# A change to a kernel

A Trainium2 kernel in raw Bass for eight cores. Each change is traced through the code before it is run; then its result is given, and at the end why.

## The inputs

From the reference program:

~~~python
D_MODEL = 1024
BATCH = 8
SEQ = 4096
DEPTH = 4
DEC_BATCH = 8
DEC_SEQ = 64
PAST_LEN = 2048
CHUNK = 64
D_MIX = D_MODEL
D_CONV = D_MIX // 2
D_POOL = D_MIX - D_CONV
CONV_WIDTH = 31
POOL_WINDOWS = (2, 4, 8, 16)
N_POOL_GROUPS = len(POOL_WINDOWS)
POOL_GROUP = D_POOL // N_POOL_GROUPS
MAX_POOL = max(POOL_WINDOWS)
D_FF = 4 * D_MODEL
PLE_DIM = 256
EPS = 1e-6
kernel_name = "hybrid_conv_pool_stream_step"
def setup_inputs(seed: int = 0) -> dict:
    key = jax.random.key(seed)
    ks = jax.random.split(key, 24)
    f32 = jnp.float32
    nrm = lambda k, s, sc: (jax.random.normal(k, s, f32) * sc).astype(f32)
    return {
        "x_prompt": nrm(ks[0], (BATCH, SEQ, D_MODEL), 1.0),
        "x_sample": nrm(ks[1], (DEC_BATCH, DEC_SEQ, D_MODEL), 1.0),
        "p_prompt": nrm(ks[2], (DEPTH, BATCH, SEQ, PLE_DIM), 1.0),
        "p_sample": nrm(ks[3], (DEPTH, DEC_BATCH, DEC_SEQ, PLE_DIM), 1.0),
        "cache_conv": nrm(ks[4], (DEPTH, DEC_BATCH, CONV_WIDTH - 1, D_CONV), 1.0),
        "cache_pool": nrm(ks[5], (DEPTH, DEC_BATCH, MAX_POOL - 1, D_POOL), 1.0),
        "w_in": nrm(ks[6], (DEPTH, D_MODEL, 2 * D_CONV + D_POOL), D_MODEL ** -0.5),
        "conv_w": nrm(ks[7], (DEPTH, CONV_WIDTH, D_CONV), CONV_WIDTH ** -0.5),
        "conv_b": nrm(ks[8], (DEPTH, D_CONV), 0.02),
        "ln_g": 1.0 + nrm(ks[9], (DEPTH, D_CONV), 0.05),
        "ln_b": nrm(ks[10], (DEPTH, D_CONV), 0.02),
        "pool_w": nrm(ks[11], (DEPTH, N_POOL_GROUPS, POOL_GROUP, POOL_GROUP), POOL_GROUP ** -0.5),
        "pool_scale": 1.0 + nrm(ks[12], (DEPTH, D_POOL), 0.05),
        "w_out": nrm(ks[13], (DEPTH, D_MIX, D_MODEL), D_MIX ** -0.5),
        "g_mix": 1.0 + nrm(ks[14], (DEPTH, D_MODEL), 0.05),
        "g_ffn": 1.0 + nrm(ks[15], (DEPTH, D_MODEL), 0.05),
        "g_ple": 1.0 + nrm(ks[16], (DEPTH, D_MODEL), 0.05),
        "w_ff1": nrm(ks[17], (DEPTH, D_MODEL, D_FF), D_MODEL ** -0.5),
        "w_ff2": nrm(ks[18], (DEPTH, D_FF, D_MODEL), D_FF ** -0.5),
        "w_ple": nrm(ks[19], (DEPTH, PLE_DIM, D_MODEL), PLE_DIM ** -0.5),
        "w_gate": nrm(ks[20], (DEPTH, D_MODEL, D_MODEL), D_MODEL ** -0.5),
        "g_final": 1.0 + nrm(ks[21], (D_MODEL,), 0.05),
    }
~~~

## The kernel

This version passes the check below. Parts that the changes do not touch are left out, as marked.

~~~python
import collections
import contextlib
import itertools
import numpy as np
import concourse.bass as bass
import concourse.mybir as mybir
from concourse.bass_utils import run_bass_kernel_spmd
F32 = mybir.dt.float32
BF16 = mybir.dt.bfloat16
ALU = mybir.AluOpType
AF = mybir.ActivationFunctionType
AX = mybir.AxisListType
NCORES = 8
D = 1024
KD = D // 128
SEQ = 4096
DEC = 64
DEPTH = 4
# ... lines 19 to 22 left out
T = 512
NTILE = SEQ // T
UW = 2048
POOL_W = (2, 4, 8, 16)
P = 8
N = T // P
NS = DEC // P
NG = 32
CH = 16
NK = 5
NX = NK * P
SW = 8 * NX * CH
NV = 3 * KD + 4 * 3
C_GMIX, C_GFFN, C_GPLE, C_LG, C_LB, C_PS = 0, 8, 16, 24, 28, 32
C_GFIN = DEPTH * NV
NCOL = C_GFIN + KD
U_W, U_O, U_F1, U_F2, U_G, U_P, NU = 0, 6, 10, 26, 42, 46, 47
CV = ((0, 6), (6, 4), (10, 4), (14, 4), (18, 4), (22, 4), (26, 4), (30, 4), (34, 4), (38, 4), (42, 5))
NI = NTILE * DEPTH
ITEMS = [(t, l) for l in range(DEPTH) for t in range(NTILE)]
INDEX = {it: i for i, it in enumerate(ITEMS)}
FIRST = [min(i for i in range(NI) if ITEMS[i][1] == l) for l in range(DEPTH)]
LEAVES = [i + 2 >= NI or ITEMS[i + 2][0] != ITEMS[i][0] for i in range(NI)]
# ... lines 46 to 51 left out
CV_SLOT = {}
for l_ in range(1, DEPTH):
    for n_ in range(NCV):
        CV_SLOT[32 * (FIRST[l_ - 1] + 1) + n_ * 32 * (FIRST[l_] - FIRST[l_ - 1] - 2) // NCV] = (l_, n_)
class Plan:
    def __init__(self, kind):
        self.kind = kind
        self.sg, self.g, self.sy, self.xq, self.sm = 0, (3, 4), -1, (), 6
        self.w, self.c, self.ln, self.q, self.si, self.o, self.sf = (8, 9, 10), (11, 12, 14, 15), 16, 20, 21, (22, 23), 25
        if kind in ("first", "fresh", "result"):
            self.xq, self.sm = (5, 6, 7, 8), 9
            self.w, self.c, self.ln, self.q, self.si, self.o, self.sf = (11, 12, 13), (14, 15, 17, 18), 19, 23, 24, (25, 26), 28
        if kind == "result":
            self.sy, self.xq, self.sm = 6, (7, 8, 8, 9), 10
            self.w, self.c, self.ln, self.q, self.si, self.o, self.sf = (12, 13, 14), (15, 16, 18, 19), 20, 24, 25, (26, 27), 29
class Steps:
# ... lines 68 to 72 left out
    def at(self, l, name):
        if name in self.last:
            return len(self.names) * DEPTH + self.last.index(name) + 1
        return len(self.names) * l + self.names.index(name) + 1
# ... lines 77 to 84 left out
def plan_of(j):
    if j < 1:
        return Plan("first")
    if layer_of(j - 1) == DEPTH - 1:
        return Plan("result")
    return Plan("fresh" if LEAVES[j - 1] else "normal")
def x_loads(i):
    return sum(1 for k in range(i % 2, i + 1, 2) if k < 2 or LEAVES[k - 2])
def results(i):
    return sum(1 for k in range(i + 1) if ITEMS[k][1] == DEPTH - 1)
def sample_mix(j):
    return FIRST.index(j + 1) if j + 1 in FIRST else None
def sample_gate(j):
    return FIRST.index(j - 1) if j - 1 in FIRST else None
def sample_ff(j):
    return FIRST.index(j) if j in FIRST else None
def build_program():
    nc = bass.Bass("TRN2", target_bir_lowering=False)
    def din(name, shape):
        return nc.dram_tensor(name, list(shape), F32, kind="ExternalInput").ap()
    def dout(name, shape):
        return nc.dram_tensor(name, list(shape), F32, kind="ExternalOutput").ap()
    def dscratch(name, shape):
        return nc.dram_tensor(name, list(shape), BF16, kind="Internal").ap()
    xp = din("xp", [NTILE, KD, 128, T]); xs = din("xs", [128, KD * DEC])
    pp = din("pp", [DEPTH, NTILE, 2, 128, T]); psm = din("psm", [DEPTH, 2, 128, DEC])
    cc = din("cc", [DEPTH, 128, NG * 4]); cpl = din("cpl", [DEPTH, 128, 4 * P * 2])
    tabd = din("tabd", [128, NCOL]); cbd = din("cbd", [128, DEPTH * NG])
    wall = din("wall", [DEPTH, NU, 128, UW]); cw = din("cw", [DEPTH, 4, 128, 8 * NX])
    pwall = din("pwall", [DEPTH, 128, 512])
    yp = dout("yp", [NTILE, KD, 128, T]); ys = dout("ys", [128, KD * DEC])
# ... lines 116 to 119 left out
    xb = nc.dram_tensor("xb", [NTILE, KD, 128, T], F32, kind="Internal").ap()
    with contextlib.ExitStack() as st:
# ... lines 122 to 125 left out
        x = [sb("x%d" % s, [128, KD, T], F32) for s in range(2)]
        h = [sb("h%d" % s, [128, KD, T], BF16) for s in range(2)]
# ... lines 128 to 133 left out
        taps = sb("taps", [128, 8 * NX], F32); mask = sb("mask", [128, CH], F32)
        pt = sb("pt", [128, 2, T], BF16)
        c2 = sb("c2", [128, NG, 4 + N], BF16)
        cv = sb("cv", [128, 4, T], F32)
        cvg = cv.reshape([128, 8, 4, N])
        X = sb("X", [128, 4, T], F32)
        cb = X.bitcast(BF16).reshape([128, 8 * T])[:, 0:NG * (4 + N)].rearrange("p (q n) -> p q n", n=4 + N)
        cbm = cb.rearrange("p (b m) n -> p b m n", m=4)
        Xa = X.reshape([128, P, 4, N])
# ... lines 143 to 150 left out
        tab = sb("tab", [128, NCOL], F32); cbt = sb("cbt", [128, DEPTH * NG], F32)
# ... lines 152 to 157 left out
        xS = sb("xS", [128, KD, DEC], F32); hS = sb("hS", [128, KD, DEC], BF16)
        hidS = sb("hidS", [128, 32, DEC], BF16); sqS = sb("sqS", [128, KD, DEC], BF16)
        rS = sb("rS", [128, DEC], F32); tS = sb("tS", [128, KD, DEC], F32)
        hfS = hidS.bitcast(F32).reshape([128, 1024])
# ... lines 162 to 164 left out
        c2S = hidS.reshape([128, 2048])[:, 1664:2048].rearrange("p (g n) -> p g n", n=4 + NS)
        lqS = sqS.bitcast(F32).reshape([128, NG, NS])
        cS = tS.bitcast(BF16).reshape([128, 1024])[:, 512:896].rearrange("p (q n) -> p q n", n=4 + NS)
# ... lines 168 to 175 left out
        setup = sem("setup"); ready = sem("ready"); dset = sem("dset"); gset = sem("gset")
        cvd = [[sem("cvd%d_%d" % (a, g)) for g in range(len(CV))] for a in range(2)]
        tpl = sem("tpl"); dSm = sem("dSm"); cvp = [sem("cvp%d" % a) for a in range(2)]
# ... lines 179 to 184 left out
        xl = [[sem("xl%d%d" % (s, i)) for i in range(2)] for s in range(2)]
# ... lines 186 to 200 left out
        tp = Steps(sPE, "st_m ln q st_f st_g ple", ("st_y",))
# ... lines 202 to 205 left out
        def tcol(l, base, k):
            c = C_GFIN + k if l is None else l * NV + base + k
            return tab[:, c:c + 1]
        def tcols(l, base, n, w):
            c = C_GFIN if l is None else l * NV + base
            return tab[:, c:c + n].rearrange("p (k o) -> p k o", o=1).to_broadcast([128, n, w])
        def over(t2, n, w):
            return t2.rearrange("p (o n) -> p o n", o=1).to_broadcast([128, n, w])
# ... lines 214 to 219 left out
        def mx_base(j):
            return {-1: 0, 0: 10, NI: 20 + 14 * (NI - 2) + 4}.get(j, 20 + 14 * (j - 1))
# ... lines 222 to 228 left out
        for j in range(-1, NI + 1):
            if j >= 1:
                MX += [(j - 1, U_G + q, pG, 16 * (j - 1) + 4 * (q + 1)) for q in range(4)]
            if j + 1 < NI:
# ... lines 233 to 243 left out
        FF_AT = load_counts([n // 32 for n in range(32 * NI)], NF)
        MX_AT = load_counts([u[0] for u in MX], NM)
        SM_AT = [sum(1 for k in range(n % 2, n + 1, 2) if k // 4 not in FIRST) for n in range(4 * NI)]
        ONE_AT = load_counts(range(NI), 1)
        def stored(e, sems, n):
            e.wait_ge(sems[n % len(sems)], 16 * (n // len(sems) + 1))
        def copied(e, i, u):
            l = layer_of(i)
            if l and i == FIRST[l]:
# ... lines 253 to 264 left out
        def load_mx(e, n):
            i, u = MX[n][0:2]
            if n >= NM and MX[n - NM][0] == 0:
                stored(e, wmx, MX0.index(n - NM))
            if i == 1:
                stored(e, wmx, [MX[k][1] for k in MX0].index(u))
# ... lines 271 to 273 left out
        def load_sm(e, n):
            i, m = divmod(n, 4)
            l = layer_of(i)
            if (n - 2) // 4 in FIRST:
                matrix_stored(e, l, (n - 2) % 4)
            if i - 1 in FIRST:
# ... lines 280 to 283 left out
        def load_wpl(e, i):
# ... lines 285 to 287 left out
            if l and i == FIRST[l]:
# ... lines 289 to 295 left out
        def used_units(j, f):
            p = plan_of(j)
            used = []
            if j >= 1 and f in p.g:
                used += [mx_gate(j, 2 * p.g.index(f) + q) for q in range(2)]
            if j + 1 < NI and f in p.w:
                used += [mx_w(j, 2 * p.w.index(f) + q) for q in range(2)]
# ... lines 303 to 308 stand in the diff
                u = (U_F1 if f < 16 else U_F2 - 16) + f
                e.wait_ge(ffl[0][f % NF], 16 * FF_AT[f][1])
                e.dma_start(out=wb[0, u], in_=ffr[f % NF][:, :]).then_inc(wff[f % NF], 16)
            for n in used_units(j, f):
                if MX[n][0] == 0:
                    e.wait_ge(mxl[0][n % NM], 16 * MX_AT[n][1])
                    e.dma_start(out=wb[0, MX[n][1]], in_=mxr[n % NM][:, :]).then_inc(wmx[MX0.index(n) % NM], 16)
            if j + 1 in FIRST:
                l = layer_of(j + 1)
                for m in range(4):
# ... lines 319 to 328 stand in the diff
            if j == 1 and f == p.g[0]:
                e.wait_ge(pll[0], 16)
                e.dma_start(out=wb[0, U_P], in_=plw[:, :]).then_inc(wpe, 16)
        def loads(e, j, f, mine):
            p = plan_of(j)
            if 0 <= j < NI:
                n = 32 * j + f
                if n + NF < 32 * NI and mine((n + NF) // 32):
                    e.wait_ge(pF, 40 * j + 2 * f + 2 if f < 16 else 40 * j + 33 + (f - 16) // 2)
                    load_ff(e, n + NF)
            for n in used_units(j, f):
# ... lines 340 to 347 stand in the diff
            if j in FIRST and f == 2 and mine(j + 1):
                for m in range(2):
                    e.wait_ge(pC, 4 * j + 3 + m)
                    load_sm(e, 4 * (j + 1) + m)
            if 1 <= j < NI and f == p.g[1] + 1 and mine(j):
# ... lines 353 to 356 left out
            if j + 2 < NI and f == p.q and mine(j + 2):
# ... lines 358 to 361 left out
        def col2(w, k, mm):
            return w[:, k * 256 + mm * 128:k * 256 + mm * 128 + 128]
        def mixbank(j, q):
            return bkM[(44 * (j + 1) + q) % 3]
        def mixbank_free(e, j, q):
            jp, qp = divmod(44 * (j + 1) + q - 3, 44)
            jp -= 1
            if jp < -1 or (qp < 16 and jp < 1) or (qp >= 16 and jp + 1 >= NI):
# ... lines 370 to 372 left out
            elif qp < 24:
                e.wait_ge(dC if qp % 2 else aGl, 4 * (jp + 1) + (qp - 16) // 2 + 1)
            elif qp < 28:
                e.wait_ge(aU, 4 * (jp + 1) + qp - 24 + 1)
            elif qp < 32:
                e.wait_ge(dCv, 4 * (jp + 1) + qp - 28 + 1)
            elif qp < 36:
# ... lines 380 to 390 left out
        def pe(e):
# ... lines 392 to 394 left out
            def stat_s(l, kind):
                e.wait_ge(sACT, ta.at(l, "sq_" + kind))
                for k in range(KD):
                    inst = e.matmul(bkS[:, 0:DEC], lhsT=ones_d[:, :], rhs=sqS[:, k, :], start=k == 0, stop=k == KD - 1)
                tp.mark(inst, l, "st_" + kind)
            def ff1(j, f):
# ... lines 401 to 405 left out
                for mm in range(2):
                    o = 2 * f + mm
                    bk = bkF[(40 * j + o) % 3]
                    ffbank_free(e, 40 * j + o)
                    for k in range(KD):
                        if o == 0:
                            e.wait_ge(dH["f"], 8 * j + k + 1)
                        inst = e.matmul(bk[:, 0:T], lhsT=col2(w, k, mm), rhs=h[s][:, k, :], start=k == 0, stop=k == KD - 1)
                    if ls is not None:
                        if o == 0:
                            e.wait_ge(sDVE, td.at(ls, "h_f"))
                        elif o % 8 == 0:
                            e.wait_ge(sACT, ta.at(ls, "r%d" % (o // 8 - 1)))
                        oo = (o % 8) * DEC
                        for k in range(KD):
                            inst = e.matmul(bkS[:, oo:oo + DEC], lhsT=col2(w, k, mm), rhs=hS[:, k, :], start=k == 0, stop=k == KD - 1)
# ... lines 422 to 445 left out
            def gate(j, m):
# ... lines 447 to 449 left out
                q, mm = m // 2, m % 2
                n = mx_gate(j, q)
                w = mxr[n % NM]
                if mm == 0:
# ... lines 454 to 456 left out
                for k in range(KD):
                    if m == 0:
                        e.wait_ge(dH["g"], 8 * i + k + 1)
                    inst = e.matmul(bk[:, 0:T], lhsT=col2(w, k, mm), rhs=h[s][:, k, :], start=k == 0, stop=k == KD - 1)
                inst.then_inc(pG, 1)
                if ls is not None:
                    if m == 0:
                        e.wait_ge(sDVE, td.at(ls, "h_g"))
                    for k in range(KD):
                        e.matmul(bkS[:, m * DEC:(m + 1) * DEC], lhsT=col2(w, k, mm), rhs=hS[:, k, :], start=k == 0, stop=k == KD - 1)
# ... lines 467 to 471 left out
                for k in range(2):
                    inst = e.matmul(bk[:, 0:T], lhsT=plw[:, k * D + m * 128:k * D + (m + 1) * 128], rhs=pt[:, k, :],
                                    start=k == 0, stop=k == 1)
                inst.then_inc(pG, 1)
            def ple_s(l):
                e.wait_ge(spl, 16 * (l + 1))
                e.wait_ge(sACT, ta.at(l, "tt"))
                for m in range(KD):
# ... lines 480 to 483 left out
            def w_in(j, idx):
# ... lines 485 to 489 left out
                mm = idx % 2
                if mm == 0:
# ... lines 492 to 494 left out
                for k in range(KD):
                    if idx == 0:
                        e.wait_ge(dH["m"], 8 * i + k + 1)
                    inst = e.matmul(bk[:, 0:T], lhsT=col2(w, k, mm), rhs=h[s][:, k, :], start=k == 0, stop=k == KD - 1)
                if ls is not None:
                    if idx == 0:
                        e.wait_ge(sDVE, td.at(ls, "h_m"))
                    elif idx == 8:
                        e.wait_ge(sDVE, td.at(ls, "tl"))
                    oo = (idx % 2) * 256 + (idx // 2) * DEC if idx < 8 else (idx - 8) * DEC
                    for k in range(KD):
                        inst = e.matmul(bkS[:, oo:oo + DEC], lhsT=col2(w, k, mm), rhs=hS[:, k, :], start=k == 0, stop=k == KD - 1)
                inst.then_inc(pW, 1)
            def conv(j, m):
# ... lines 509 to 512 left out
                if i in FIRST:
                    e.wait_ge(dSm, 2 * (4 * layer_of(i) + m + 1))
# ... lines 515 to 520 left out
                for g in range(8):
                    for k in range(NK):
                        c0 = g * NX * CH + P * (NK - 1 - k) * CH
                        inst = e.matmul(bk[:, g * N:(g + 1) * N], lhsT=w[:, c0:c0 + 128], rhs=c2[:, 4 * g + m, k:k + N],
                                        start=k == 0, stop=k == NK - 1)
                if ls is not None:
# ... lines 527 to 529 left out
                    for g in range(8):
                        for k in range(NK):
                            c0 = g * NX * CH + P * (NK - 1 - k) * CH
# ... lines 533 to 536 left out
            def ln_stat(j):
# ... lines 538 to 545 left out
                inst.then_inc(pL, 1)
                if ls is not None:
                    e.wait_ge(sDVE, td.at(ls, "sc"))
# ... lines 549 to 565 stand in the diff
                                        start=True, stop=True)
                    tp.mark(inst, ls, "q")
            def w_out(j, m):
# ... lines 569 to 573 left out
                mm = m % 2
                if mm == 0:
# ... lines 576 to 580 left out
                for kk, k in enumerate((4, 5, 6, 7, 0, 1, 2, 3)):
                    if m == 0 and k < 4:
                        e.wait_ge(aSi, 4 * i + k + 1)
                    inst = e.matmul(bk[:, 0:T], lhsT=col2(w, k, mm), rhs=h[s][:, k, :], start=kk == 0, stop=kk == 7)
                if ls is not None:
# ... lines 586 to 588 left out
                    for kk, k in enumerate((4, 5, 6, 7, 0, 1, 2, 3)):
                        inst = e.matmul(bkS[:, m * DEC:(m + 1) * DEC], lhsT=col2(w, k, mm), rhs=hS[:, k, :], start=kk == 0, stop=kk == 7)
                inst.then_inc(pO, 1)
            e.wait_ge(ready, 2)
            for j in range(-1, NI + 1):
                p = plan_of(j)
                mix = j + 1 < NI
                for f in range(32):
                    if 0 <= j < NI:
# ... lines 598 to 601 left out
                    if j >= 1:
                        if f == p.sg:
                            e.wait_ge(aR["f"], 2 * min(j + 1, NI))
# ... lines 605 to 607 left out
                        if f in p.g:
                            for m in range(4):
                                gate(j, 4 * p.g.index(f) + m)
# ... lines 611 to 616 left out
                    if mix:
                        if f == p.sm:
                            if p.kind == "result":
# ... lines 620 to 623 left out
                        if f in p.w:
                            for q in range(4):
                                w_in(j, 4 * p.w.index(f) + q)
                        if f in p.c:
# ... lines 628 to 635 stand in the diff
                        if f == p.sf:
                            stat("f", j + 1, sq0[3])
                            if sample_mix(j) is not None:
                                stat_s(sample_mix(j), "f")
        def act(e):
            def square(kind, n, k, src):
                acc, sq = (acc1, sq1) if kind == "g" else (acc0, sq0)
                nb = len(sq)
                if k > nb:
                    e.wait_ge(gA[kind], 7 * n + k - nb)
                e.activation(out=acc[:, :] if k == 0 else sq[k % nb][:, :], in_=src, func=AF.Square).then_inc(aQ[kind], 1)
# ... lines 647 to 653 left out
                ta.mark(e.activation(out=sqS[:, :, :], in_=xS[:, :, :], func=AF.Square), l, "sq_" + kind)
            def root_s(l, kind):
                e.wait_ge(sPE, tp.at(l, "st_" + kind))
# ... lines 657 to 665 stand in the diff
                        g = o // 8
                        ta.mark(e.activation(out=hidS[:, 8 * g:8 * g + 8, :], in_=phases(bkS[:, 0:512], DEC), func=AF.Relu), ls, "r%d" % g)
            def gate(j, m):
# ... lines 669 to 673 left out
            def gate_square(j, k):
                i = j - 1
                if layer_of(i) < DEPTH - 1 and LEAVES[i]:
                    return
                e.wait_ge(dXG, 8 * i + k + 1)
                if layer_of(i) == DEPTH - 1:
# ... lines 680 to 685 stand in the diff
                if m == 3:
                    e.wait_ge(dC, 4 * i + 1)
                e.activation(out=tg[m % 3][:, :], in_=mixbank(j, 16 + 2 * m)[:, 0:T], func=AF.Tanh, scale=0.5).then_inc(aGl, 1)
            def halos(j):
# ... lines 690 to 695 left out
                if ti == 0:
                    z = zero.rearrange("p (a b) -> p a b", b=1)
                    e.activation(out=cb[:, :, 0:4], in_=z.to_broadcast([128, NG, 4]), func=AF.Copy).then_inc(aHc, 1)
                    e.activation(out=ub[:, :, :, 0:2], in_=zero.rearrange("p (a b c) -> p a b c", b=1, c=1).to_broadcast([128, 4, P, 2]),
# ... lines 700 to 723 left out
            def ln_square(j, m):
                i = j + 1
                e.wait_ge(dCv, 4 * i + m + 1)
# ... lines 727 to 732 stand in the diff
                e.wait_ge(dV, 2 * i + 2)
                e.activation(out=rs[:, :], in_=m2[:, :], func=AF.Ln).then_inc(aLr, 1)
                e.wait_ge(aLr, 2 * i + 1)
                e.activation(out=rs[:, :], in_=rs[:, :], func=AF.Exp, scale=-0.5).then_inc(aLr, 1)
            def ln_root_s(l):
                e.wait_ge(sPE, tp.at(l, "ln"))
# ... lines 739 to 755 left out
            def mix_s(l):
                i = FIRST[l]
# ... lines 758 to 765 left out
            def u_evict_s(l):
                e.wait_ge(pW, 12 * FIRST[l] + 12)
                ta.mark(e.activation(out=ubS[:, :, :, 2:2 + NS], in_=bkS[:, 0:256].rearrange("p (m a n) -> p m a n", m=4, n=NS),
                                     func=AF.Copy), l, "u")
                e.wait_ge(sACT, ta.at(l, "u"))
                if l:
# ... lines 772 to 778 stand in the diff
                for f in range(32):
                    if j >= 1 and f == 0:
# ... lines 781 to 787 stand in the diff
                            square_s(sample_gate(j), "g")
                    if 0 <= j < NI and f >= 18 and f % 2 == 0:
                        k = (f - 18) // 2
                        e.wait_ge(dF, 8 * j + k + 1)
                        square("g", j, k, x[j % 2][:, k, :])
                    if j >= 1:
# ... lines 794 to 817 left out
                        if f == p.sy:
                            root("y", results(j - 1) - 1)
                            if sample_gate(j) is not None:
# ... lines 821 to 830 stand in the diff
                            ls = sample_mix(j)
                            if ls is not None:
# ... lines 833 to 840 left out
                        if f in p.w:
                            q = p.w.index(f)
# ... lines 843 to 857 left out
                        if f in p.c:
                            ln_square(j, p.c.index(f))
# ... lines 860 to 864 left out
                                ta.mark(e.activation(out=lqS[:, :, :], in_=cvS[:, :, :], func=AF.Square), ls, "lq")
                        if f == p.ln:
# ... lines 867 to 874 stand in the diff
                                silu(j, m)
                            if sample_mix(j) is not None:
                                ls = sample_mix(j)
                                e.wait_ge(sxm, 128 * (ls + 1))
                                for m in range(4):
                                    ta.mark(e.activation(out=phases(hS[:, m, :], NS), in_=XS[:, :, m, :], func=AF.Silu, bias=tcol(ls, C_LB, m),
                                                         scale=tcol(ls, C_LG, m)), ls, "si%d" % m)
                        if f in p.o:
                            for m in range(4):
                                k = 4 * p.o.index(f) + m
                                e.wait_ge(dXO, 8 * i + k + 1)
                                square("f", i, k, x[i % 2][:, k, :])
# ... lines 887 to 893 left out
        def dve(e):
            def scale_rows(kind, n, s, l, gbase):
                r = r0
                e.wait_ge(aR[kind], 2 * n + 2)
                for k in range(KD):
                    e.scalar_tensor_tensor(out=ybuf(k) if kind == "y" else h[s][:, k, :], in0=ybuf(k) if kind == "y" else x[s][:, k, :],
                                           scalar=tcol(l, gbase, k), in1=r[:, :], op0=ALU.mult, op1=ALU.mult).then_inc(dH[kind], 1)
            def scale_rows_s(l, kind, gl, gbase):
                e.wait_ge(sACT, ta.at(l, "ex_" + kind))
                td.mark(e.tensor_tensor(out=tS[:, :, :], in0=xS[:, :, :], in1=tcols(gl, gbase, KD, DEC), op=ALU.mult), l, "t_" + kind)
                e.wait_ge(sDVE, td.at(l, "t_" + kind))
                if kind == "y":
                    td.mark(e.tensor_tensor(out=xS[:, :, :], in0=tS[:, :, :], in1=over(rS[:, :], KD, DEC), op=ALU.mult), l, "y")
                else:
                    td.mark(e.tensor_tensor(out=hS[:, :, :], in0=tS[:, :, :], in1=over(rS[:, :], KD, DEC), op=ALU.mult), l, "h_" + kind)
# ... lines 909 to 956 left out
            def conv_evict(j, m):
# ... lines 958 to 962 left out
                bias = cbt[:, l * NG:(l + 1) * NG].rearrange("p (g m) -> p g m", m=4)[:, :, m:m + 1].to_broadcast([128, 8, N])
# ... lines 964 to 970 left out
                e.tensor_tensor(out=sq0[0][:, :] if m == 3 else tg[1][:, :], in0=tg[1][:, :],
                                in1=(tg[2], acc0, r0)[m - 1][:, :], op=ALU.add).then_inc(dL2, 1)
# ... lines 973 to 986 stand in the diff
                i = j + 1
                hv = phases(h[i % 2][:, 4 + g, :], N)
# ... lines 989 to 992 left out
                if tile_of(i) == 0:
                    n = 4 * layer_of(i) + GORD.index(g)
# ... lines 995 to 1007 left out
            def conv_evict_s(l):
                e.wait_ge(pC, 4 * FIRST[l] + 4)
                bias = cbt[:, l * NG:(l + 1) * NG].rearrange("p (g o) -> p g o", o=1).to_broadcast([128, NG, NS])
# ... lines 1011 to 1056 left out
            e.tensor_reduce(out=mask[:, :], in_=tg[1][:, 0:128].rearrange("p (b c) -> p c b", c=CH), axis=AX.X, op=ALU.add).then_inc(dset, 1)
            e.memset(zero[:, :], 0.0).then_inc(ready, 1)
            e.wait_ge(dset, 6 + 1 + 3 + 7 + 15 + 1)
            e.wait_ge(setup, 32)
            for j in range(-1, NI + 1):
                p = plan_of(j)
                mix = j + 1 < NI
                for f in range(32):
                    if 0 <= j < NI and 1 <= f <= 16:
                        hid_square(j, f - 1)
                    if 0 <= j < NI and f >= 17 and f % 2 == 1:
# ... lines 1068 to 1071 left out
                    if j >= 1:
# ... lines 1073 to 1076 left out
                        if f in p.g:
                            for m in range(4):
                                gate(j, 4 * p.g.index(f) + m)
# ... lines 1080 to 1091 left out
                    if mix:
# ... lines 1093 to 1099 left out
                        if f in p.w[0:2]:
                            glu(j, 2 * p.w.index(f))
                            glu(j, 2 * p.w.index(f) + 1)
                            if f == p.w[1] and ls is not None:
                                glu_s(ls)
# ... lines 1105 to 1117 stand in the diff
                                ln_apply_s(ls)
                                for g in GORD:
                                    pool_diff_s(ls, g)
# ... lines 1121 to 1124 left out
                        if f in p.o:
                            for m in range(4):
                                out_add(j, 4 * p.o.index(f) + m)
# ... lines 1128 to 1134 left out
        def pool(e):
# ... lines 1136 to 1196 left out
            def convert(l, n):
                if n == 6:
                    e.dma_start(out=pwb[l], in_=pwall[l]).then_inc(cvp[l % 2], 16)
                    return
                u = n if n < 6 else n - 1
                g = [a for a, (u0, c) in enumerate(CV) if u0 <= u < u0 + c][0]
                e.dma_start(out=wb[l, u], in_=wall[l, u]).then_inc(cvd[l % 2][g], 16)
# ... lines 1204 to 1209 left out
            v = ones_b.rearrange("p (a c) -> p a c", c=CH)
            e.wait_ge(gset, 3)
            e.affine_select(out=v, in_=v, compare_op=ALU.is_ge, fill=0.0, base=0, pattern=[[-CH, P], [0, CH]],
                            channel_multiplier=1).then_inc(gset, 1)
            e.wait_ge(gset, 4)
            e.affine_select(out=v, in_=v, compare_op=ALU.is_ge, fill=0.0, base=CH - 1, pattern=[[CH, P], [0, CH]],
# ... lines 1216 to 1223 left out
            for hh in range(2):
                e.wait_ge(xl[0][hh], 16)
            load_wpl(e, 0)
            for j in range(-1, NI + 1):
                p = plan_of(j)
                mix = j + 1 < NI
# ... lines 1230 to 1244 stand in the diff
                        add("g", j, (f - 18) // 2)
                    if j >= 1:
                        kind, n = ("y", results(j - 1) - 1) if layer_of(j - 1) == DEPTH - 1 else ("m", j + 1)
# ... lines 1248 to 1256 left out
                        if f == 8 and j < NI:
                            e.wait_ge(pG, 16 * j)
                            e.dma_start(out=pt[:, :, :], in_=pp[layer_of(j), tile_of(j)].rearrange("k p t -> p k t")).then_inc(ptl, 16)
# ... lines 1260 to 1263 left out
                    if mix:
                        if f in p.xq:
                            for k in [k for k in range(KD) if p.xq[k // 2] == f]:
# ... lines 1267 to 1280 left out
                        if f == p.ln:
# ... lines 1282 to 1287 left out
                                sample_windows(sample_mix(j))
                        if f in p.o:
                            for m in range(4):
# ... lines 1291 to 1296 stand in the diff
                if l:
                    e.wait_ge(yst[hh], 16 * OUT_AT[INDEX[(ti, l - 1)]])
                src = xb if l else xp
                e.dma_start(out=x[i % 2][:, 4 * hh:4 * hh + 4, :],
                            in_=src[ti][4 * hh:4 * hh + 4].rearrange("k p t -> p k t")).then_inc(xl[i % 2][hh], 16)
            def store_x(i, hh):
# ... lines 1303 to 1312 stand in the diff
            for j in range(-1, NI + 1):
                p = plan_of(j)
                mix = j + 1 < NI
# ... lines 1316 to 1322 stand in the diff
                    if j >= 1 and LEAVES[j - 1] and f in p.g:
                        hh = p.g.index(f)
                        e.wait_ge(dXG, 8 * (j - 1) + 4 * hh + 4)
                        if mix:
# ... lines 1327 to 1337 left out
                    if mix:
                        l = layer_of(i)
                        ls = sample_mix(j)
                        if f == p.w[1]:
                            e.wait_ge(aHc, i + 1)
                            e.wait_ge(dC, 4 * i + 4)
                            for b in range(P):
                                e.dma_start(out=c2[CH * b:CH * (b + 1), :, :], in_=cb[:, 4 * b:4 * b + 4, :]).then_inc(cmv, 16)
                            if ls is not None:
                                e.wait_ge(sACT, ta.at(ls, "hc"))
                                e.wait_ge(sDVE, td.at(ls, "c"))
                                for b in range(P):
                                    e.dma_start(out=c2S[CH * b:CH * (b + 1), :, :],
# ... lines 1351 to 1366 left out
                        if f == p.ln + 1:
                            e.wait_ge(dMu, 2 * i + 2)
                            e.wait_ge(gMu, 2 * i + 2)
                            for a in range(P):
                                e.dma_start(out=Xa[:, a, :, :], in_=cv[CH * a:CH * (a + 1), :, :]).then_inc(xmv, 16)
                            if ls is not None:
                                e.wait_ge(sDVE, td.at(ls, "mu"))
                                for a in range(P):
                                    e.dma_start(out=XS[:, a, :, :],
                                                in_=cvS[CH * a:CH * (a + 1), :, :]).then_inc(sxm, 16)
# ... lines 1377 to 1389 left out
def lay_tokens(a, n):
    s = a.shape
    t = s[-2] // (P * n)
    a = a.reshape(s[:-2] + (t, n, P, s[-1]))
    k = len(s) - 2
    return a.transpose(tuple(range(k)) + (k, k + 3, k + 2, k + 1)).reshape(s[:-2] + (t, s[-1], P * n))
def inputs(x_prompt, x_sample, p_prompt, p_sample, cache_conv, cache_pool, w_in, conv_w, conv_b,
           ln_g, ln_b, pool_w, pool_scale, w_out, g_mix, g_ffn, g_ple, w_ff1, w_ff2, w_ple, w_gate, g_final):
    f = lambda a: np.ascontiguousarray(np.asarray(a, dtype=np.float32))
    tab = np.zeros((128, NCOL), np.float32)
    for l in range(DEPTH):
        for (v, base, nk) in ((g_mix, C_GMIX, KD), (g_ffn, C_GFFN, KD), (g_ple, C_GPLE, KD),
                              (ln_g, C_LG, 4), (ln_b, C_LB, 4), (pool_scale, C_PS, 4)):
            tab[:, l * NV + base:l * NV + base + nk] = f(v[l]).reshape(nk, 128).T
    tab[:, C_GFIN:C_GFIN + KD] = f(g_final).reshape(KD, 128).T
    cbl = f(conv_b).reshape(DEPTH, 4, CH, 8).transpose(2, 0, 3, 1).reshape(CH, DEPTH * NG)
    cwl = np.zeros((DEPTH, P, CH, 4, 8, NX), np.float32)
    wt = f(conv_w).reshape(DEPTH, CW, 4, CH, 8).transpose(0, 3, 2, 4, 1)
    for b in range(P):
        for x_ in range(NX):
            j = x_ + b - 9
            if 0 <= j < CW:
                cwl[:, b, :, :, :, NX - 1 - x_] = wt[..., j]
    cwl = cwl.transpose(0, 3, 1, 2, 4, 5).reshape(DEPTH, 4, 128, 8 * NX)
    win, wo, w1, w2, wg, wp = f(w_in), f(w_out), f(w_ff1), f(w_ff2), f(w_gate), f(w_ple)
    def cols(w):
        return w.reshape(DEPTH, KD, 128, 256).transpose(0, 2, 1, 3).reshape(DEPTH, 128, UW)
# ... lines 1417 to 1420 left out
    for m in range(8):
        for half in range(2):
            b = w2[:, 2048 * half:2048 * half + 2048, 128 * m:128 * m + 128]
            units.append(b.reshape(DEPTH, 16, 128, 128).transpose(0, 2, 1, 3).reshape(DEPTH, 128, UW))
    units += [cols(wg[:, :, 256 * q:256 * q + 256]) for q in range(4)]
    units.append(wp.reshape(DEPTH, 2, 128, D).transpose(0, 2, 1, 3).reshape(DEPTH, 128, UW))
    wall = np.stack(units, 1)
    shared = {"wall": np.ascontiguousarray(wall), "cw": np.ascontiguousarray(cwl), "tabd": tab,
              "cbd": np.ascontiguousarray(np.tile(cbl, (P, 1))),
              "pwall": f(f(pool_w).transpose(0, 2, 1, 3)).reshape(DEPTH, 128, 512)}
    in_maps = []
    for i in range(NCORES):
        m = dict(shared)
        m["xp"] = f(lay_tokens(f(x_prompt[i]), N)).reshape(NTILE, KD, 128, T)
        m["xs"] = f(lay_tokens(f(x_sample[i]), NS).reshape(KD, 128, DEC).transpose(1, 0, 2)).reshape(128, KD * DEC)
        m["pp"] = f(lay_tokens(f(p_prompt[:, i]), N)).reshape(DEPTH, NTILE, 2, 128, T)
        m["psm"] = f(lay_tokens(f(p_sample[:, i]), NS)).reshape(DEPTH, 2, 128, DEC)
        c = np.zeros((DEPTH, 32, DC), np.float32)
        c[:, 2:] = f(cache_conv[:, i])
        m["cc"] = f(c.reshape(DEPTH, 4, P, 4, CH, 8).transpose(0, 4, 5, 3, 2, 1)).reshape(DEPTH, 128, NG * 4)
        u = np.zeros((DEPTH, 16, DC), np.float32)
        u[:, 1:] = f(cache_pool[:, i])
        m["cpl"] = f(u.reshape(DEPTH, 2, P, 4, 128).transpose(0, 4, 3, 2, 1)).reshape(DEPTH, 128, 4 * P * 2)
        in_maps.append(m)
    return in_maps
def outputs(r):
    def back(a, n):
        t = a.size // (D * P * n)
        return a.reshape(t, D, P, n).transpose(0, 3, 2, 1).reshape(t * P * n, D)
    def hist(a, n, skip):
        return a.reshape(DEPTH, 128, 4, P, n).transpose(0, 4, 3, 2, 1).reshape(DEPTH, P * n, DC)[:, skip:]
    ncore = len(r)
    y_prompt = np.stack([back(r[i]["yp"], N) for i in range(ncore)], 0)
    y_sample = np.stack([back(np.ascontiguousarray(r[i]["ys"].reshape(128, KD, DEC).transpose(1, 0, 2)), NS) for i in range(ncore)], 0)
# ... lines 1455 to 1458 left out
    return tuple(a.astype(np.float32) for a in (y_prompt, y_sample, n_cp, n_pp, n_cs, n_ps))
# ... lines 1460 to 1466 left out
~~~

## The check

Each version is built for the chip and then run in the instruction-level simulator with its race detector on. The run must end, and the outputs must be finite and agree with the reference within bounds. A version can fail by a data race, a semaphore race, a deadlock, NaN or inf, wrong values, a read of memory that it has not written, or a refusal by the build. The simulator fills memory that was never written with NaN and refuses most reads of bytes that still belong to an earlier tile.

## Change 1, to the kernel above

~~~diff
--- before.py
+++ after.py
@@ -303,6 +303,16 @@
             if j + 1 < NI and f in p.o:
                 used += [mx_o(j, 2 * p.o.index(f) + q) for q in range(2)]
             return used
+        def taps_of(l, m):
+            return pt.bitcast(F32).reshape([128, T])[:, 0:8 * NX] if l == 0 and m % 2 else taps
+        def taps_there(e, l, m):
+            e.wait_ge(tpl, 16 * (4 * l + m + 1 if l else 2 * (m // 2) + 2))
+        def load_taps(e, l, m):
+            if l == 0 and m >= 2:
+                e.wait_ge(dSm, 2 * (m - 1))
+            elif l:
+                e.wait_ge(dSm, 2 * (4 * l + m))
+            e.dma_start(out=taps_of(l, m)[:, :], in_=cw[l, m]).then_inc(tpl, 16)
         def write_back(e, j, f):
             p = plan_of(j)
             if j == 0:
@@ -319,10 +329,8 @@
                     if f == (9, 10, p.c[2], p.c[3])[m]:
                         e.wait_ge(dSm, 2 * (4 * l + m + 1))
                         e.dma_start(out=swb[l, m], in_=smr[m % 2][:, :]).then_inc(wsm[m % 2], 16)
-                    if f == (0, 6, 9, p.c[1] + 1)[m]:
-                        if 4 * l + m >= 1:
-                            e.wait_ge(dSm, 2 * (4 * l + m))
-                        e.dma_start(out=taps[:, :], in_=cw[l, m]).then_inc(tpl, 16)
+                    if f == ((0, 6, 9, p.c[1] + 1) if l else (-1, -1, 0, 0))[m]:
+                        load_taps(e, l, m)
             if j == -1 and f == p.q:
                 e.wait_ge(wpll[0], 16)
                 e.dma_start(out=pwb[0], in_=wpl[:, :]).then_inc(wpw, 16)
@@ -340,8 +348,8 @@
                 if n + NM < len(MX) and mine(MX[n + NM][0]):
                     e.wait_ge(MX[n][2], MX[n][3])
                     load_mx(e, n + NM)
-            if j + 1 < NI and f in p.c:
-                n = 4 * (j + 1) + p.c.index(f)
+            if j + 1 < NI and f in p.c[0:2] + (29, 31):
+                n = 4 * (j + 1) + (p.c[0:2] + (29, 31)).index(f)
                 if n + 2 < 4 * NI and mine((n + 2) // 4) and (n + 2) // 4 not in FIRST and n // 4 not in FIRST:
                     e.wait_ge(pC, n + 1)
                     load_sm(e, n + 2)
@@ -549,17 +557,17 @@
                     e.matmul(bkS[:, 256:256 + NS], lhsT=ones_b[:, :], rhs=s12S[:, 0:NS], start=True, stop=True)
                     inst = e.matmul(bkS[:, 264:264 + NS], lhsT=ones_b[:, :], rhs=s12S[:, NS:2 * NS], start=True, stop=True)
                     tp.mark(inst, ls, "ln")
-            def pool_mm(j):
+            def pool_mm(j, groups):
                 i = j + 1
                 s = i % 2
                 ls = sample_mix(j)
                 e.wait_ge(wpll[ONE_AT[i][0]], 16 * ONE_AT[i][1])
                 e.wait_ge(dPd, 4 * i + 4)
-                for g in range(4):
+                for g in groups:
                     bk = mixbank(j, 32 + g)
                     mixbank_free(e, j, 32 + g)
                     e.matmul(bk[:, 0:T], lhsT=wpl[:, g * 128:(g + 1) * 128], rhs=h[s][:, 4 + g, :], start=True, stop=True).then_inc(pQ, 1)
-                if ls is not None:
+                if ls is not None and 3 in groups:
                     e.wait_ge(sDVE, td.at(ls, "d0"))
                     for g in range(4):
                         inst = e.matmul(bkS[:, g * DEC:(g + 1) * DEC], lhsT=wpl[:, g * 128:(g + 1) * 128], rhs=hS[:, 4 + g, :],
@@ -628,8 +636,8 @@
                             conv(j, p.c.index(f))
                         if f == p.ln:
                             ln_stat(j)
-                        if f == p.q:
-                            pool_mm(j)
+                        if f in (p.q - 1, p.q):
+                            pool_mm(j, (0, 1) if f < p.q else (2, 3))
                         if f in p.o:
                             for m in range(4):
                                 w_out(j, 4 * p.o.index(f) + m)
@@ -657,9 +665,9 @@
                 ta.mark(e.activation(out=rS[:, :], in_=bkS[:, 0:DEC], func=AF.Ln, bias=epsb[:, 0:1]), l, "ln_" + kind)
                 e.wait_ge(sACT, ta.at(l, "ln_" + kind))
                 ta.mark(e.activation(out=rS[:, :], in_=rS[:, :], func=AF.Exp, scale=-0.5), l, "ex_" + kind)
-            def relu(j, f):
+            def relu(j, f, mms):
                 ls = sample_ff(j)
-                for o in (2 * f, 2 * f + 1):
+                for o in [2 * f + mm for mm in mms]:
                     e.wait_ge(pF, 40 * j + o + 1)
                     e.activation(out=hid[:, o, :], in_=bkF[(40 * j + o) % 3][:, 0:T], func=AF.Relu).then_inc(aRl, 1)
                     if ls is not None and o % 8 == 7:
@@ -680,6 +688,12 @@
                     square("y", results(i) - 1, k, ybuf(k))
                 elif not LEAVES[i]:
                     square("m", j + 1, k, x[i % 2][:, k, :])
+            def loaded_squares(j, f):
+                i = j + 1
+                p = plan_of(j)
+                for k in [k for k in range(KD) if p.xq[k // 2] == f]:
+                    e.wait_ge(xl[i % 2][k // 4], 16 * x_loads(i))
+                    square("m", i, k, x[i % 2][:, k, :])
             def glu(j, m):
                 i = j + 1
                 e.wait_ge(pW, 12 * i + 2 * m + 1)
@@ -727,6 +741,8 @@
                 e.activation(out=phases((tg[1], tg[2], acc0, r0)[m][:, :], N), in_=conv_out(m), func=AF.Square).then_inc(aLq, 1)
             def ln_root(j):
                 i = j + 1
+                if i == 0:
+                    e.wait_ge(setup, 32)
                 e.wait_ge(pL, i + 1)
                 e.activation(out=mn[:, :], in_=bkT[:, 0:N], func=AF.Copy).then_inc(aLm, 1)
                 e.activation(out=m2[:, :], in_=bkT[:, 0:N], func=AF.Square).then_inc(aLm, 1)
@@ -772,7 +788,6 @@
                     e.wait_ge(sso, 16 * l)
                 ta.mark(e.activation(out=hoS[:, :, :, :], in_=ubS[:, :, :, NS:NS + 2], func=AF.Copy), l, "su")
             e.wait_ge(ready, 2)
-            e.wait_ge(setup, 32)
             for j in range(-1, NI + 1):
                 p = plan_of(j)
                 mix = j + 1 < NI
@@ -781,7 +796,10 @@
                         e.wait_ge(dF, 8 * (j - 1) + 8)
                         square("g", j - 1, 7, x[(j - 1) % 2][:, 7, :])
                     if 0 <= j < NI and f < 16:
-                        relu(j, f)
+                        relu(j, f, (0,))
+                        if mix and p.kind != "result" and f in p.xq[2:]:
+                            loaded_squares(j, f)
+                        relu(j, f, (1,))
                     if j >= 1 and f == 0:
                         if sample_gate(j) is not None:
                             e.wait_ge(sDVE, td.at(sample_gate(j), "xf"))
@@ -821,10 +839,8 @@
                                 root_s(DEPTH - 1, "y")
                     if mix:
                         i = j + 1
-                        if f in p.xq:
-                            for k in [k for k in range(KD) if p.xq[k // 2] == f]:
-                                e.wait_ge(xl[i % 2][k // 4], 16 * x_loads(i))
-                                square("m", i, k, x[i % 2][:, k, :])
+                        if f in (p.xq if j < 0 or p.kind == "result" else p.xq[:2]):
+                            loaded_squares(j, f)
                         if f == p.sm:
                             if p.kind == "result":
                                 e.wait_ge(dH["y"], 8 * results(j - 1))
@@ -867,8 +883,8 @@
                             ln_root(j)
                             if sample_mix(j) is not None:
                                 ln_root_s(sample_mix(j))
-                        if f == p.q:
-                            for g in range(4):
+                        if f in (p.q - 1, p.q):
+                            for g in (0, 1) if f < p.q else (2, 3):
                                 pool_evict(j, g)
                         if f == p.si:
                             for m in range(4):
@@ -973,14 +989,14 @@
             def build(j, m):
                 i = j + 1
                 l = layer_of(i)
-                e.wait_ge(tpl, 16 * (4 * l + m + 1))
+                taps_there(e, l, m)
                 if 4 * i + m >= 2:
                     e.wait_ge(pC, 4 * i + m - 1)
                 if m >= 2:
                     matrix_stored(e, l, m - 2)
                 for hf in range(2):
                     e.tensor_tensor(out=smr[m % 2][:, hf * SW // 2:(hf + 1) * SW // 2].rearrange("p (y c) -> p y c", c=CH),
-                                    in0=taps[:, hf * 4 * NX:(hf + 1) * 4 * NX].rearrange("p (y o) -> p y o", o=1).to_broadcast([128, 4 * NX, CH]),
+                                    in0=taps_of(l, m)[:, hf * 4 * NX:(hf + 1) * 4 * NX].rearrange("p (y o) -> p y o", o=1).to_broadcast([128, 4 * NX, CH]),
                                     in1=mask[:, :].rearrange("p (o c) -> p o c", o=1).to_broadcast([128, 4 * NX, CH]),
                                     op=ALU.mult).then_inc(dSm, 1)
             def pool_diff(j, g):
@@ -1105,13 +1121,17 @@
                         if f in p.c:
                             m = p.c.index(f)
                             conv_evict(j, m)
+                            if i == 0 and m < 2:
+                                build(j, m + 2)
                             if m:
                                 ln_sum(j, m)
                             pool_diff(j, GORD[m])
                             if m == 3 and ls is not None:
                                 conv_evict_s(ls)
-                        if i in FIRST and f in (5, 7, p.c[1], p.c[1] + 1):
-                            build(j, (5, 7, p.c[1], p.c[1] + 1).index(f))
+                        if i in FIRST and f in (5, 7):
+                            build(j, (5, 7).index(f))
+                        if i in FIRST and i and f in (p.c[1], p.c[1] + 1):
+                            build(j, 2 + f - p.c[1])
                         if f == p.ln:
                             ln_apply(j)
                             if ls is not None:
@@ -1230,15 +1250,13 @@
                 i = j + 1
                 for f in range(32):
                     loads(e, j, f, lambda n: n < 1)
-                    if j == -1 and f == p.c[3]:
+                    if j == -1 and f == p.c[0]:
                         for n in range(NF):
                             load_ff(e, n)
                     if j == 0 and f == 2:
                         load_plw(e, 0)
                         e.dma_start(out=pt[:, :, :], in_=pp[0, 0].rearrange("k p t -> p k t")).then_inc(ptl, 16)
                         e.dma_start(out=pS[:, :, :], in_=psm[0].rearrange("k p t -> p k t")).then_inc(spl, 16)
-                    if 32 * j + f in CV_SLOT:
-                        convert(*CV_SLOT[32 * j + f])
                     if j >= 1 and f == 0:
                         add("g", j - 1, 7)
                     if 0 <= j < NI and f >= 20 and f % 2 == 0:
@@ -1291,6 +1309,8 @@
                                 k = 4 * p.o.index(f) + m
                                 if k:
                                     add("f", i, k)
+                    if 32 * j + f in CV_SLOT:
+                        convert(*CV_SLOT[32 * j + f])
         def sp(e):
             def load_x(i, hh):
                 ti, l = ITEMS[i]
@@ -1303,10 +1323,12 @@
                 dst = yp if layer_of(i) == DEPTH - 1 else xb
                 e.dma_start(out=dst[tile_of(i)][4 * hh:4 * hh + 4].rearrange("k p t -> p k t"),
                             in_=(cv, X)[hh][:, :, :]).then_inc(yst[hh], 16)
+            for m in range(2):
+                load_taps(e, 0, m)
+            e.dma_start(out=tab[:, :], in_=tabd[:, :]).then_inc(setup, 16)
+            e.dma_start(out=cbt[:, :], in_=cbd[:, :]).then_inc(setup, 16)
             for hh in range(2):
                 load_x(0, hh)
-            e.dma_start(out=tab[:, :], in_=tabd[:, :]).then_inc(setup, 16)
-            e.dma_start(out=cbt[:, :], in_=cbd[:, :]).then_inc(setup, 16)
             e.dma_start(out=xS.rearrange("p k n -> p (k n)"), in_=xs[:, :]).then_inc(sxl, 16)
             e.dma_start(out=hcS[:, :], in_=cc[0]).then_inc(shc, 16)
             e.dma_start(out=huS.rearrange("p m a n -> p (m a n)"), in_=cpl[0]).then_inc(shu, 16)
@@ -1316,7 +1338,7 @@
                 i = j + 1
                 for f in range(32):
                     write_back(e, j, f)
-                    if j == -1 and f == p.ln:
+                    if j == -1 and f == p.si:
                         for hh in range(2):
                             load_x(1, hh)
                     loads(e, j, f, lambda n: n >= 1)
~~~

### Trace

1. Hunks in order.
 - `taps_of`, `taps_there` and `load_taps` are new. Layer 0's odd m uses `pt` viewed as F32, cut to 8*NX = 320 columns. Semaphores are `tpl` and `dSm`.
 - `write_back`: layer 0's taps m=2,3 are issued at f=0; layers 1..3 keep their old slots.
 - `loads`: `load_sm` for idx 2,3 moves to f=29 and 31.
 - PE and ACT: `pool_mm` and `pool_evict` split over p.q-1 and p.q.
 - ACT: `relu` splits, with `loaded_squares` between its halves for xq[2:]; `setup` wait moves to `ln_root`.
 - DVE: `build` uses the new helpers; layer 0's builds 2,3 sit in the conv loop.
 - Pool: first `load_ff` moves from p.c[3] to p.c[0]; `convert` goes to the end of each f.
 - SP: taps 0,1, `tab` and `cbt` go before x; `load_x(1,..)` moves to p.si.

2. Is the view legal? `pt` is [128,2,512] BF16, which is 2048 bytes per partition. As F32 that is [128,512], and 0:320 uses 1280 bytes. `hfS` is formed by the same BF16-to-F32 cast and reshape. The result is sliced again exactly as `cb` is. DVE reads SBUF, SP writes it by DMA. No dtype cast occurs, since `cw` is F32. Legal.

3. `tpl` counts for layer 0. Taps 0 and 1 are issued together, giving 32 in all. `taps_there` asks 16*(2*(m//2)+2), so 32 for m=0,1 and 64 for m=2,3. The Trainium skill's DMA page warns that two DMAs in flight on one semaphore can fill a partial count. Is there such a partial count? No: 32 needs both complete, and load 2 waits `dSm` >= 2, which build 0 raises only after its own wait for 32 passed. Loads 2 and 3 may overlap each other, but 64 is again the full sum.

4. Overwriting tap buffers. Load 2 writes `taps` after `dSm` >= 2 (build 0's two halves finished). Load 3 writes `pt` after `dSm` >= 4 (build 1 finished). For layer 1, m=0: wait `dSm` >= 8, then `tpl` reaches 80 = 16*(4+0+1). Layer 3, m=3: wait `dSm` >= 30, `tpl` 256. Each load in layers 1..3 follows all earlier builds, so those go one at a time.

5. Can SP stall at j=-1, f=0? It waits for `dSm` 4, so for DVE builds at f=5 and 7. DVE needs `setup` 32 and `tpl` 32, all issued before the SP loop, and builds 0,1 skip the `pC` and `matrix_stored` waits. Kind "first" has p.sm=9, so the m-scaling comes after build 1. SP proceeds, then stores matrices 0 and 1 at f=9 and 10.

6. Builds 2 and 3 in the conv loop, p.c=(14,15,17,18). At f=14 `conv_evict(j,0)` precedes build 2, which waits `tpl` 64, `pC` >= 1 and store 0. At f=15 build 3 waits `pC` >= 2 and store 1. Both stores were issued at SP f=9,10, before SP's f=12 mixing DMAs. PE's conv 2 at f=17 waits `dSm` >= 6 and conv 3 `dSm` >= 8. `smr` slots 0 and 1 are overwritten only after conv and store. For layers 1..3, `2 + f - p.c[1]` gives 2 and 3 at the old places. No cycle.

7. The riskiest reuse: Pool loads `pt` with `pp[0, 0]` at j=0, f=2, with no printed wait on `dSm`. Does that race with build 3's read? Pool first runs `add("f", i, k)` at j=-1, f=25,26, consuming squares that ACT issues after `dXO` >= 8*i+k+1. `dXO` comes from DVE's `out_add`, downstream of w_out, the LN and conv 3, and conv 3 waited `dSm` >= 8. The body of `add` is left out, but it sums those squares and must wait for them. So build 3 has completed before Pool reaches the load. Whether another view of `pt` exists is in left-out lines.

8. ACT without the early `setup` wait. Printed uses of `tab` are in silu and the sample silu at p.si=24. `ln_root` at f=19 for i=0 waits `setup` 32 first, and `pool_evict` now starts at 22, still later. Squares, halos and tanh as printed use no `tab`. `ready` still covers the memsets.

9. `pool_mm` split. PE's mix-bank numbers 32,33 then 34,35 stay in sequence; no w_in, conv or w_out falls between p.q-1 and p.q. Bank 35 needs 32 evicted, which ACT does at p.q-1. Banks 33 and 34 need `dCv` for convs 2 and 3, from p.c. `dPd` 4*i+4 is reached at p.c[3], 15 against 19 in the normal plan. The sample matmuls run once, with group 3, and keep their `d0` wait. This closes.

10. Split relu. Kinds "first" at j=0 and "fresh" have xq (5,6,7,8): k=0..3 after both relus at f=5,6; k=4,5 and 6,7 between the halves at f=7,8. "result" keeps its full xq at the old place, j=-1 uses the full list, "normal" has none; every k occurs once, in order. Can ACT block PE into a cycle while waiting for x? At f=7 SP may need `pF` for o=15, whose bank needs only relu of o=12. At f=8 o=17 needs o=14, already done. The square k=7 needs `gA` from adds of earlier k: `sq0[3]` shows at least four buffers, so `gA` is at most 7n+3, reached by Pool at f=6 (k=2,3). At f=8 Pool's `pG` wait concerns gates from f=3,4. No cycle among printed lines; the exact SP line issuing the x load is left out.

11. `load_sm` at 29 and 31. n stays 4*(j+1)+idx, waiting `pC` n+1; order and counts are unchanged, and the next consumer is conv of the following j at f >= 11. The f==2 loads after a FIRST tile are skipped by the same `n // 4 not in FIRST`. Order holds.

12. Pool and SP moves. The first NF ring loads have no earlier ring reader among printed lines, and ff1 at j=0 waits for them. `convert` keys start at 32, with order and semaphores kept; it moves only within one f. `load_x(1)` at f=24 precedes its j=0 use at f=5, and SP gets there without needing x[1].

13. Weighing. The riskiest access is `pt` as a tap buffer; `load_taps`'s `dSm` waits close it on one side, and the chain `dSm` 8, conv 3, `dXO`, "f" adds closes it on the other. The relu split is the next risk, closed by three banks and the k ordering. No fault follows from the printed lines, so the forecast is a pass, with residual doubt on left-out aliases and on ACT uses of `tab` before the LN.

Verdict before the run: it passes the check (chance of passing: 82 in 100).

### Result

The version passed the check. It also gave the right result on a Trainium2 chip.

## Why change 1 passed

A near version failed with a data race:

~~~text
RaceCondition: Single-core race (core 0)
WRITE(sqm2) without proper synchronization with prior op READ(sqm2) which is Pool instruction #1484, but this WRITE is only synchronized with Pool instructions through #1482.
Prior Instruction I-57884 :  PL TensorTensor out=[dt.float32@acc0_set:[[512, 128], [1, 512]]] in=[dt.float32@acc0_set:[[512, 128], [1, 512]], dt.bfloat16@sqm2_set:[[512, 128], [1, 512]]] op=AluOpType.add  update:S[gAm]++1
Current Instruction I-45707 : ACT Activation out=[dt.bfloat16@sqm2_set:[[512, 128], [1, 512]]] in=[dt.float32@x0_set+1024:[[4096, 128], [1, 512]], 0, 1, 0] func=ActivationFunctionType.Square  update:S[aQm]++1
~~~

From that version to this one:

~~~diff
--- before.py
+++ after.py
@@ -798,5 +798,5 @@
                     if 0 <= j < NI and f < 16:
                         relu(j, f, (0,))
-                        if mix and f in p.xq[2:]:
+                        if mix and p.kind != "result" and f in p.xq[2:]:
                             loaded_squares(j, f)
                         relu(j, f, (1,))
@@ -840,5 +840,5 @@
                     if mix:
                         i = j + 1
-                        if f in (p.xq if j < 0 else p.xq[:2]):
+                        if f in (p.xq if j < 0 or p.kind == "result" else p.xq[:2]):
                             loaded_squares(j, f)
                         if f == p.sm:
~~~

The delicate place is `xq` for "result", `(7, 8, 8, 9)`, where slot 8 appears twice. `loaded_squares` picks every k with `p.xq[k // 2] == f`, so one call at f=8 emits k=2, 3, 4 and 5. Slicing this tuple would put 8 into both `p.xq[2:]` and `p.xq[:2]`. The passing version excludes that by `p.kind != "result"` between the relu halves and by keeping the full `p.xq` at the old place, so each k is squared once. For "first" and "fresh", `(5, 6, 7, 8)` has no repeat, so the slices are disjoint.

The near version lacks both tests and calls twice at f=8. The message fits the second k=2: its input is `x0_set+1024`, which is 2 * 512, and its output is `sqm2`. `square` waits on `gA` only when `k > nb`, and `sq0[3]` shows at least four buffers, so k=2 has no wait of its own. With four, the first k=5 had waited for `gA` 7n+1, the add for k=1. The Pool add still reading `sqm2` is then likely the one for the first k=2. The deciding rule comes from the code: a buffer is reused safely only if each k is issued once, in order. `aQm` would also gain four extra counts per such tile; what follows from them was not run.

The trace in hindsight. The forecast was right. Step 10 decided it: ""result" keeps its full xq at the old place" and "every k occurs once, in order" both hold, though the repeated 8 that makes the exclusion necessary was never named.

Step 11 is false in "The f==2 loads after a FIRST tile are skipped by the same `n // 4 not in FIRST`". That test guards the moved loads at f=29 and 31; the `f == 2` branch runs under `j in FIRST` and supplies the loads that the test skips.

Step 7 rested on the left-out body of `add`, step 8 on left-out uses of `tab` (the body of `silu`, which it counts as printed, is among the left-out lines), step 10 on the left-out SP x load. The pass settles the race doubt on `pt` and the stall doubt for the simulator; the chip gave the right result.

To carry over. When a loop driven by a slot tuple is split into two slices, check every plan's tuple for a value that falls into both slices, since a repeated call can write a rotating buffer again at an index that carries no wait for that buffer's reader.
